# A change to a kernel

A Trainium2 kernel in raw Bass. Each change is traced through the code before it is run; then its result is given, and at the end why.

## The inputs

From the reference program:

~~~python
D_MODEL = 1024
BATCH = 1
SEQ = 512
DEPTH = 2
HEAD_DIM = 64
N_HEADS_A = D_MODEL // (2 * HEAD_DIM)
N_KV_GROUPS = 2
HEADS_PER_GROUP = N_HEADS_A // N_KV_GROUPS
A_WIDTH = N_HEADS_A * HEAD_DIM
KV_WIDTH = N_KV_GROUPS * HEAD_DIM
ROPE_DIM = HEAD_DIM // 4
ROPE_THETA = 500000.0
CMP_BLOCK = 32
CMP_STRIDE = 16
CMP_HIDDEN = 2 * HEAD_DIM
SEL_BLOCK = 64
SEL_TOPK = 16
WINDOW = 512
Q_CHUNK = 128
N_BRANCH = 3
CONV_WIDTH = 3
B_WIDTH = D_MODEL - A_WIDTH
P_IN = A_WIDTH + 6 * KV_WIDTH + N_BRANCH * N_HEADS_A + 3 * B_WIDTH
POOL_WINDOWS = (2, 4, 8, 16)
POOL_GROUP = D_MODEL // len(POOL_WINDOWS)
D_FF = 2816
N_EVEN = (DEPTH + 1) // 2
N_ODD = DEPTH // 2
EPS = 1e-6
NEG = -1e30
kernel_name = 'hybrid_nsa_shortconv_pool_macaron'
_drawn_inputs = setup_inputs
def setup_inputs(seed: int = 0) -> dict:
    key = jax.random.key(seed)
    ks = jax.random.split(key, 20)
    f32 = jnp.float32
    def nrm(k, shape, fan_in):
        return jax.random.normal(k, shape, f32) * (fan_in ** -0.5)
    def gain(k, shape):
        return 1.0 + 0.02 * jax.random.normal(k, shape, f32)
    x = jax.random.normal(ks[0], (BATCH, SEQ, D_MODEL), f32)
    positions = jnp.broadcast_to(jnp.arange(SEQ, dtype=jnp.int32), (BATCH, SEQ))
    return {
        'x': x,
        'positions': positions,
        'ffn_norm': gain(ks[1], (DEPTH, 2, D_MODEL)),
        'ffn_w_gate': nrm(ks[2], (DEPTH, 2, D_MODEL, D_FF), D_MODEL),
        'ffn_w_up': nrm(ks[3], (DEPTH, 2, D_MODEL, D_FF), D_MODEL),
        'ffn_w_down': nrm(ks[4], (DEPTH, 2, D_FF, D_MODEL), D_FF),
        'mix_norm': gain(ks[5], (DEPTH, D_MODEL)),
        'hyb_w_in': nrm(ks[6], (N_EVEN, D_MODEL, P_IN), D_MODEL),
        'hyb_q_norm': gain(ks[7], (N_EVEN, HEAD_DIM)),
        'hyb_k_norm': gain(ks[8], (N_EVEN, N_BRANCH, HEAD_DIM)),
        'hyb_cmp_pos': 0.02 * jax.random.normal(ks[9], (N_EVEN, 2, CMP_BLOCK, HEAD_DIM), f32),
        'hyb_cmp_w1': nrm(ks[10], (N_EVEN, 2, CMP_BLOCK * HEAD_DIM, CMP_HIDDEN), CMP_BLOCK * HEAD_DIM),
        'hyb_cmp_w2': nrm(ks[11], (N_EVEN, 2, CMP_HIDDEN, HEAD_DIM), CMP_HIDDEN),
        'hyb_conv_w': nrm(ks[12], (N_EVEN, CONV_WIDTH, B_WIDTH), CONV_WIDTH),
        'hyb_w_out': nrm(ks[13], (N_EVEN, A_WIDTH + B_WIDTH, D_MODEL), A_WIDTH + B_WIDTH),
        'pool_w': nrm(ks[14], (N_ODD, len(POOL_WINDOWS), POOL_GROUP, POOL_GROUP), POOL_GROUP),
        'pool_scale': 0.5 + 0.05 * jax.random.normal(ks[15], (N_ODD, D_MODEL), f32),
    }
def setup_inputs(seed=0):
    import zlib
    import numpy as np
    out = dict(_drawn_inputs(seed))
    spreads = {}
    factors = {'ffn_norm': 3.444,
     'hyb_q_norm': 8.0,
     'hyb_k_norm': 8.0,
     'hyb_cmp_pos': 8.0,
     'pool_scale': 8.0}
    for name, (base, spread) in spreads.items():
        noise = np.random.default_rng([zlib.crc32(name.encode()), seed]).standard_normal(out[name].shape)
        drawn = base * np.exp(spread * noise) if base else spread * noise
        out[name] = jnp.asarray(drawn.astype(out[name].dtype))
    for name, factor in factors.items():
        out[name] = (out[name] * factor).astype(out[name].dtype)
    return out
~~~

## The kernel

This version passes the check below. Parts that the changes do not touch are left out, as marked.

~~~python
from contextlib import ExitStack
import numpy as np
import concourse.bass as bass
from concourse import mybir
F32 = mybir.dt.float32
F32R = mybir.dt.float32r
BF16 = mybir.dt.bfloat16
I32 = mybir.dt.int32
ALU = mybir.AluOpType
ACT = mybir.ActivationFunctionType
AX_X = mybir.AxisListType.X
P = 128
# ... lines 13 to 22 left out
NCP = 32
# ... lines 24 to 74 left out
def shape_constants():
# ... lines 76 to 88 left out
    n = np.arange(NCP)
    for q in range(NQ):
        bad = (16 * n[None, :] + 31 > q * P + r[:, None]) | (n[None, :] >= NC)
        c[:, C_CMASK + q * NCP:C_CMASK + (q + 1) * NCP] = np.where(bad, NEG, 0.0)
# ... lines 93 to 105 left out
        rest -= part
    return out + [float(np.float32(rest))]
PI_PARTS = circle_parts()
ROUND = 1.5 * 2.0 ** 23
def at_least(eng, sem, value):
    if isinstance(value, int) and value <= 0:
        return
    eng.wait_ge(sem, value)
def build(nc, A, out):
    with ExitStack() as ctx:
        def sb(name, shape, dt=F32, where=ctx):
            return where.enter_context(nc.sbuf_tensor(name, shape, dt))
        def sem(name):
            return ctx.enter_context(nc.semaphore(name))
        consts = sb("consts", [P, N_CONST])
        ident_b = sb("ident_b", [P, P], BF16)
        ones_r = sb("ones_r", [P, P], F32R)
        mask_b = sb("mask_b", [P, P + NQ * NCP], BF16)
        cols = sb("cols", [P, N_ROWS])
        x_t = sb("x_t", [P, KD * T])
        with ExitStack() as before_output:
            xg_hi = sb("xg_hi", [P, KD * T], F32R, before_output)
        out_rows = sb("out_rows", [P, NQ, D])
        xg_lo = sb("xg_lo", [P, KD * T], F32R)
        raw = sb("raw", [P, 4, KH2 * P])
        w_hi = sb("w_hi", [P, 2, KH2 * P], F32R)
        w_lo = sb("w_lo", [P, 2, KH2 * P], F32R)
        with ExitStack() as at_sums:
            ss_parts = sb("ss_parts", [P, 2, T], F32R, at_sums)
        work = sb("work", [P, 2, T])
        scratch = sb("scratch", [P, 4, T])
        work2, sq, ss, ms = (scratch[:, i, :] for i in range(4))
        rstd = sb("rstd", [P, T])
        cos_t = sb("cos_t", [P, TE])
        sin_t = sb("sin_t", [P, TE])
        w2_raw = sb("w2_raw", [P, 2, 2, DH])
        half = sb("half", [P, 1])
        token = sb("token", [P, 80])
        sums_t, root_t, rstd_t, one_col, eps_q_col = (token[:, a:b] for a, b in ((0, 8), (8, 12), (12, 16), (16, 17), (17, 18)))
        ang, turns, step_ = sin_t[:, 0:T], cos_t[:, 0:T], ss[:, :]
        eps_col = sb("eps_col", [P, 1])
        with ExitStack() as once:
            x_in = sb("x_in", [P, NQ, D], F32, once)
            rows = sb("rows", [N_ROWS, P], F32, once)
            pos_i = sb("pos_i", [1, T], I32, once)
            pos_f = sb("pos_f", [1, T], F32, once)
        with ExitStack() as ffn_ctx:
            act_hi = sb("act_hi", [P, KF * T], F32R, ffn_ctx)
            act_lo = sb("act_lo", [P, KF * T], F32R, ffn_ctx)
        with ExitStack() as mix_ctx:
            def mb(name, shape, dt=F32):
# ... lines 157 to 163 stand in the diff
            ob_lo = mb("ob_lo", [P, 4 * T], F32R)
            prob = mb("prob", [P, 2, PW])
            prob_c = mb("prob_c", [P, NQ, NCP])
            ptc = mb("ptc", [P, 2, T])
            vt = mb("vt", [P, T])
            gate = mb("gate", [P, 2, NQ * 24])
            with ExitStack() as before_attention:
                def eb(name, shape, dt=F32):
                    return sb(name, shape, dt, before_attention)
                m1 = eb("m1", [P, T])
                hid = eb("hid", [P, 2, 2, DH])
                hid_hi = eb("hid_hi", [P, 2, DH], F32R)
                hid_lo = eb("hid_lo", [P, 2, DH], F32R)
                w2_hi = eb("w2_hi", [P, 2, P], F32R)
                w2_lo = eb("w2_lo", [P, 2, P], F32R)
                kcv = eb("kcv", [P, 2, DH])
                kcm = eb("kcm", [P, 2, DH])
                w1_raw = eb("w1_raw", [P, 2, 2, KD * P])
            pt_even = mb("pt_even", [P, 2, 2, 2, P])
            pt_odd = mb("pt_odd", [P, 2, 4, 2, P])
            o_hi = mb("o_hi", [P, 4 * T], F32R)
# ... lines 185 to 190 stand in the diff
        ps_s = ctx.enter_context(nc.psum_tensor("ps_s", [P, 4, T], F32))
        ps_y = ctx.enter_context(nc.psum_tensor("ps_y", [P, 2, T], F32))
        ps_stat = ctx.enter_context(nc.psum_tensor("ps_stat", [P, T], F32))
        ps_aux = ctx.enter_context(nc.psum_tensor("ps_aux", [P, T], F32))
        raw_landed = [sem(f"raw_landed{i}") for i in range(4)]
        const_landed = sem("const_landed")
        gains_landed = sem("gains_landed")
        rows_landed = sem("rows_landed")
        w2_landed = sem("w2_landed")
        w1_landed = [sem(f"w1_landed{c}") for c in range(2)]
        compressed_by = sem("compressed_by")
        x_landed = [sem(f"x_landed{i}") for i in range(2 * NQ)]
        ident_landed = sem("ident_landed")
        token_sq = sem("token_sq")
        token_rstd = sem("token_rstd")
        diag_ready = sem("diag_ready")
        hi_ready = sem("hi_ready")
        lo_ready = sem("lo_ready")
        unit_done = sem("unit_done")
        rows_turned = sem("rows_turned")
        x_turned = sem("x_turned")
        consts_cast = sem("consts_cast")
        x_ready = sem("x_ready")
        xg_hi_ready = sem("xg_hi_ready")
        xg_lo_ready = sem("xg_lo_ready")
        sq_ready = sem("sq_ready")
        ss_step = sem("ss_step")
        ss_hi_ready = sem("ss_hi_ready")
        ss_lo_ready = sem("ss_lo_ready")
        stat_done = sem("stat_done")
        ms_ready = sem("ms_ready")
        root_ready = sem("root_ready")
        gate_scaled = sem("gate_scaled")
        up_scaled = sem("up_scaled")
        silu_ready = sem("silu_ready")
        a_ready = sem("a_ready")
        act_hi_ready = sem("act_hi_ready")
        act_lo_ready = sem("act_lo_ready")
        aux_done = sem("aux_done")
        aux_free = sem("aux_free")
        pos_ready = sem("pos_ready")
        pool_step = sem("pool_step")
        pos_landed = sem("pos_landed")
        pair_step = sem("pair_step")
        odd_ready = sem("odd_ready")
        sum_step = sem("sum_step")
        conv_step = sem("conv_step")
        turn_ready = sem("turn_ready")
        trig_ready = sem("trig_ready")
        mix_zeroed = sem("mix_zeroed")
# ... lines 241 to 246 left out
        blk_step = sem("blk_step")
        w2_hi_ready = sem("w2_hi_ready")
        w2_lo_ready = sem("w2_lo_ready")
        gelu_in = sem("gelu_in")
        gelu_tanh = sem("gelu_tanh")
        hid_ready = sem("hid_ready")
        hid_hi_ready = sem("hid_hi_ready")
        hid_lo_ready = sem("hid_lo_ready")
        gate_exp = sem("gate_exp")
        ob_ready = sem("ob_ready")
        ob_hi_ready = sem("ob_hi_ready")
        ob_lo_ready = sem("ob_lo_ready")
        qk_done = sem("qk_done")
        negmax_ready = sem("negmax_ready")
        exp_done = sem("exp_done")
        scale_ready = sem("scale_ready")
        pt_done = sem("pt_done")
        c_qk_done = sem("c_qk_done")
        c_max_step = sem("c_max_step")
        c_shifted = sem("c_shifted")
        c_total_step = sem("c_total_step")
        c_exp_done = sem("c_exp_done")
        c_sum_step = sem("c_sum_step")
        c_scale_ready = sem("c_scale_ready")
        c_p_scaled = sem("c_p_scaled")
        c_pt_done = sem("c_pt_done")
        c_pt_ready = sem("c_pt_ready")
        pt_by_act = sem("pt_by_act")
        pt_by_dve = sem("pt_by_dve")
        pv_done = sem("pv_done")
        o_hi_ready = sem("o_hi_ready")
        o_lo_ready = sem("o_lo_ready")
        band_landed = sem("band_landed")
        z_done = sem("z_done")
        z_by_act = sem("z_by_act")
        z_by_dve = sem("z_by_dve")
        band_done = sem("band_done")
        out_turned = sem("out_turned")
        out_copied = sem("out_copied")
        out_stored = sem("out_stored")
        ident = consts[:, C_ID:C_ID + P]
        ones = consts[:, C_ONE:C_ONE + P]
        block_ones = consts[:, C_BLK:C_BLK + P]
        rot = consts[:, C_ROT:C_ROT + P]
        freq = consts[:, C_FREQ:C_FREQ + 1]
        def tile_of(tensor, d):
            return tensor[:, bass.ds(d * T, T)]
        turned_banks = [ps_y[:, 0, :], ps_y[:, 1, :], ps_stat[:, :], ps_s[:, 3, :], ps_s[:, 1, :], ps_aux[:, :],
                        ps_y[:, 0, :], ps_y[:, 1, :]]
        squared_tokens = [work[:, 0, :], work[:, 1, :], *(scratch[:, i, :] for i in range(4)), rstd[:, :], cos_t[:, 0:T]]
        def square_of(d):
# ... lines 298 to 303 stand in the diff
            if s % 4 < 2:
                return prob[:, s % 4, :]
            return scratch[:, 2 * (s % 4) - 4:2 * (s % 4) - 2, :].rearrange("p b k -> p (b k)")
        def f32(ap):
            return ap.bitcast(F32)
        late_banks = [ps_stat[:, :], ps_y[:, 0, :], ps_y[:, 1, :], ps_aux[:, :]]
        z_banks = [[ps_s[:, b, :] for b in range(NQ)], late_banks]
        band_banks = [ps_s[:, 1, :], ps_s[:, 2, :], ps_s[:, 3, :], ps_aux[:, :], ps_stat[:, :], ps_y[:, 0, :], ps_y[:, 1, :],
                      ps_s[:, 1, :]]
        def band(g, b):
            width = min(T, b * P + P - 1 + WINDOWS[g]) - b * P
            if b:
                return consts[:, C_BAND + BAND_AT[g]:C_BAND + BAND_AT[g] + width]
            if g < 3:
                return cos_t[:, BAND_AT[g]:BAND_AT[g] + width]
            return sin_t[:, 0:width]
        block = ctx.enter_context(nc.Block())
        @block.sync
        def _(sp):
            def load_x(h):
                for q in range(NQ):
                    sp.dma_start(x_in[:, q, h * T:(h + 1) * T],
                                 A["x"][0, q * P:(q + 1) * P, h * T:(h + 1) * T]).then_inc(x_landed[NQ * h + q], 16)
            def load(n, i, *parts):
                at_least(sp, lo_ready, n - 3 + 4 * i)
                for dst, src in parts:
                    sp.dma_start(dst, src).then_inc(raw_landed[n % 4], 16)
            def slot(n, blocks=KD):
                return raw[:, n % 4, 0:blocks * P].rearrange("p (k f) -> p k f", f=P)
            def blocks_of(w):
                return w.rearrange("(k p) f -> p k f", p=P)
            def load_up(ffn, i, units=range(4)):
                for u in units:
                    n, f = U_FFN[ffn] + u, 2 * i + u // 2
                    w = A["ffn_w_up" if u % 2 else "ffn_w_gate"][ffn // 2, ffn % 2]
                    load(n, i, (slot(n), blocks_of(w[:, bass.ds(f * P, P)])))
            def load_down(ffn, i):
                for u in range(4):
                    n, d, h = U_FFN[ffn] + 2 * KF + u, 2 * i + u // 2, u % 2
                    w = A["ffn_w_down"][ffn // 2, ffn % 2]
                    load(n, i, (slot(n, KH2), blocks_of(w[h * KH2 * P:(h + 1) * KH2 * P, bass.ds(d * P, P)])))
            def load_vectors():
                sp.dma_start(consts[:, P:N_CONST], A["consts"][:, P:N_CONST]).then_inc(const_landed, 16)
                sp.dma_start(rows[R_MIX:R_PSC, :], A["mix_norm"].rearrange("l (k p) -> (l k) p", p=P)).then_inc(rows_landed, 16)
                sp.dma_start(rows[R_PSC:R_CONV, :], A["pool_scale"].rearrange("l (k p) -> (l k) p", p=P)).then_inc(rows_landed, 16)
                sp.dma_start(rows[R_CONV:R_QN, :], A["hyb_conv_w"].rearrange("l i (k p) -> (l i k) p", p=P)).then_inc(rows_landed, 16)
                for g in range(2):
                    sp.dma_start(rows[R_QN:R_KN, g * DH:(g + 1) * DH], A["hyb_q_norm"]).then_inc(rows_landed, 16)
                    sp.dma_start(rows[R_KN:R_POS, g * DH:(g + 1) * DH], A["hyb_k_norm"][0]).then_inc(rows_landed, 16)
                sp.dma_start(rows[R_POS:N_ROWS, :], A["hyb_cmp_pos"].rearrange("l c (j e) d -> (l c j) (e d)", e=2)).then_inc(rows_landed, 16)
# ... lines 354 to 420 left out
        def _(pe):
            mm = nc.tensor.matmul
            def three(bank, hi, lo, x_hi, x_lo, first, last, **kw):
                mm(bank, hi, x_hi, start=first, stop=False, **kw)
                mm(bank, hi, x_lo, start=False, stop=False, **kw)
                return mm(bank, lo, x_hi, start=False, stop=last, **kw)
            def stat(index, weights, source, cols_=T):
                at_least(pe, ms_ready, index)
                mm(ps_stat[:, 0:cols_], weights, source, start=True, stop=True).then_inc(stat_done, 1)
            def total_stat(version):
                pe.wait_ge(ss_lo_ready, SUMS_OF[version])
                at_least(pe, ms_ready, STATS.index(f"x{version}"))
# ... lines 433 to 451 left out
            def unit(n, i, bank, x_hi, x_lo, k0=0, first=True, last=True, version=None, midway=None):
                pe.wait_ge(lo_ready, n + 1 + 4 * i)
                for k in range(BLOCKS[n]):
# ... lines 455 to 458 left out
                    last_mm = three(bank, w_hi[:, n % 2, k * P:(k + 1) * P], w_lo[:, n % 2, k * P:(k + 1) * P],
                                    tile_of(x_hi, k0 + k), tile_of(x_lo, k0 + k),
                                    first and k == 0, last and k == BLOCKS[n] - 1)
                last_mm.then_inc(unit_done, 1)
            def up(ffn, version, i, peeled):
                for u in range(4):
                    n, f = U_FFN[ffn] + u, 2 * i + u // 2
                    at_least(pe, up_scaled if u % 2 else gate_scaled, KF * ffn + f - 1)
# ... lines 467 to 514 left out
            def down(ffn, version_out, i, leaving=False):
                for u in range(4):
# ... lines 517 to 520 left out
                    unit(n, i, ps_y[:, u // 2, :], act_hi, act_lo, k0=h * KH2, first=(h == 0), last=(h == 1))
# ... lines 522 to 524 left out
            def leave(d):
                pe.wait_ge(x_ready, KD * 6 + d + 1)
                at_least(pe, out_copied, d - 3)
# ... lines 528 to 542 left out
            def turn_x(q, tiles):
                pe.wait_ge(x_landed[NQ * (tiles[0] // 4) + q], 16)
                for d in tiles:
# ... lines 546 to 549 left out
                    turned = nc.tensor.transpose(turned_banks[d][:, q * P:(q + 1) * P], x_in[:, q, d * P:(d + 1) * P], ident)
                    if q == NQ - 1:
                        turned.then_inc(x_turned, 1)
# ... lines 553 to 557 left out
            def project(n, i, p, **kw):
                at_least(pe, proj_scaled, p - 3 + 4 * i)
                unit(n, i, ps_y[:, 0, :] if p == LAST_P else ps_s[:, p % 4, :], xg_hi, xg_lo, **kw)
# ... lines 561 to 577 left out
            def compress(c):
# ... lines 579 to 582 left out
                for h in range(2):
                    for k in range(KD):
                        at = c * 2 * T + (h * KD + k) * 2 * NCP
                        last_mm = mm(ps_s[:, p % 4, 0:2 * NCP], w1_raw[:, c, h, k * P:(k + 1) * P], qf[:, at:at + 2 * NCP],
# ... lines 587 to 618 left out
                project_four(0, i)
            aux_start("w2")
            pe.wait_ge(w2_lo_ready, 1)
            for c in range(2):
                pe.wait_ge(hid_lo_ready, c + 1)
                last_mm = three(ps_aux[:, c * 2 * NCP:(c + 1) * 2 * NCP], w2_hi[:, c, :], w2_lo[:, c, :],
                                hid_hi[:, c, :], hid_lo[:, c, :], True, True)
            last_mm.then_inc(aux_done, 1)
            def kc_stat():
                pe.wait_ge(head_sq, head_tiles("kc"))
                pe.wait_ge(ms_ready, STATS.index("kc"))
                mm(ps_stat[:, 0:2 * NCP], block_ones, kcm[:, 0, :], start=True, stop=True).then_inc(stat_done, 1)
            def kc_rotate():
                aux_start("rot_kc")
                pe.wait_ge(gained, head_tiles("kc"))
                mm(ps_aux[:, 0:2 * NCP], rot, kcv[:, 0, :], start=True, stop=True).then_inc(aux_done, 1)
            def vc_turn():
                aux_start("t_vc")
                for g in range(2):
                    t = nc.tensor.transpose(ps_aux[0:NCP, g * DH:(g + 1) * DH], kcv[0:DH, 1, g * NCP:(g + 1) * NCP],
                                            ident[0:DH, 0:DH])
                t.then_inc(aux_done, 1)
            def scores(j, s):
                j, s = j + s // 8, s % 8
                br, c = s // 4, s % 4
                width = (c + 1) * P
                if s == 0:
                    pe.wait_ge(rope_ready, head_tiles("q3" if j == 3 else "kc"))
                at_least(pe, exp_done, 8 * j + s - 1)
                for g in range(2):
                    bank = ps_s[:, 2 * (s % 2) + g, :]
                    mm(bank[:, c * P:width], ident_b[:, :], mask_b[:, 0:P], start=True, stop=False, skip_group_check=True)
                for g in range(2):
                    rows_ = slice(g * DH, (g + 1) * DH)
                    last_mm = mm(ps_s[:, 2 * (s % 2) + g, 0:width], qf[rows_, j * T + c * P:j * T + (c + 1) * P],
                                 keys[rows_, br, 0:width], start=False, stop=True, skip_group_check=True)
                last_mm.then_inc(qk_done, 1)
            def scores_c(j, g):
                at_least(pe, c_pt_ready, 2 * j + g)
                rows_ = slice(g * DH, (g + 1) * DH)
                mm(ps_stat[:, 0:NQ * NCP], ident_b[:, :], mask_b[:, P:P + NQ * NCP], start=True, stop=False)
                for c in range(NQ):
                    last_mm = mm(ps_stat[:, c * NCP:(c + 1) * NCP], qf[rows_, j * T + c * P:j * T + (c + 1) * P],
                                 keys_c[rows_, g * NCP:(g + 1) * NCP], start=False, stop=c == NQ - 1)
                last_mm.then_inc(c_qk_done, 1)
            def turn_c(j, g):
                pe.wait_ge(c_p_scaled, 2 * j + g + 1)
                for c in range(NQ):
                    t = nc.tensor.transpose(ps_stat[0:NCP, c * P:(c + 1) * P], prob_c[:, c, :], ident)
                t.then_inc(c_pt_done, 1)
            def turn(j, s):
# ... lines 670 to 676 stand in the diff
                    t.then_inc(pt_done, 1)
# ... lines 678 to 684 stand in the diff
                probs = turned(half_of)
                def values_of(g, k):
                    return v_t[:, br, k * P + g * DH:k * P + (g + 1) * DH]
                if br == 0:
                    at_least(pe, o_lo_ready, 2 * j + half_of - 1)
                for k in range(2 * half_of + 1):
                    for g in range(2):
                        mm(heads[g], values_of(g, k), probs[:, g, k, :, :], start=pair == 0 and k == 0, stop=False,
                           skip_group_check=True)
                k = 2 * half_of + 1
                for g in range(2):
                    last_mm = mm(heads[g][:, P:2 * P], values_of(g, k), probs[:, g, k, 1, :], start=False, stop=False,
                                 skip_group_check=True)
                if br == 1:
                    pe.wait_ge(c_pt_ready, 2 * j + 2)
                    for g in range(2):
                        last_mm = mm(heads[g], vc_t[:, g * DH:(g + 1) * DH], ptc[:, g, queries], start=False, stop=True,
                                     skip_group_check=True)
                last_mm.then_inc(pv_done, 1)
            def attend(j, first=False, last=False):
                for s in range(8):
                    if not (last and s + 2 >= 8):
                        scores(j, s + 2)
                    if s % 2 and not (first and s == 1):
                        values(j, (s - 3) // 2)
                    if s in (2, 6):
                        turn_c(j, s // 4)
                    turn(j, s)
                    if s in (3, 7) and not (last and s == 7):
                        scores_c(j + s // 7, 1 - s // 7)
            def first_scores():
                pe.wait_ge(proj_scaled, LAST_P)
                pe.wait_ge(ms_ready, STATS.index("q3") + 1)
                pe.wait_ge(consts_cast, 2)
                scores(0, 0)
                scores_c(0, 0)
                scores(0, 1)
            project_four(3, 0, (kc_stat, kc_rotate, vc_turn))
            pe.wait_ge(proj_scaled, LAST_P + 1)
            pe.wait_ge(aux_free, len(AUX))
            attend(0, first=True)
            for j in (1, 2):
                attend(j)
            attend(3, last=True)
            def from_conv(d):
                n = U_OUT + d
                at_least(pe, x_ready, KD * 2 + d - 1 if d > 1 else 0)
                pe.wait_ge(lo_ready, n + 1)
                for k in range(4, KD):
                    three(ps_s[:, 2 + d % 2, :], w_hi[:, n % 2, k * P:(k + 1) * P], w_lo[:, n % 2, k * P:(k + 1) * P],
                          tile_of(ob_hi, k - 4), tile_of(ob_lo, k - 4), k == 4, False)
            def from_attention(d):
                n = U_OUT + d
                for k in range(4):
                    last_mm = three(ps_s[:, 2 + d % 2, :], w_hi[:, n % 2, k * P:(k + 1) * P],
                                    w_lo[:, n % 2, k * P:(k + 1) * P],
                                    tile_of(o_hi, k), tile_of(o_lo, k), False, k == 3)
                last_mm.then_inc(unit_done, 1)
            from_conv(0)
            values(3, 3)
            from_conv(1)
            pe.wait_ge(o_lo_ready, 8)
# ... lines 747 to 753 left out
            def last_down(n, d, h):
# ... lines 755 to 757 left out
                unit(n, 0, ps_y[:, d % 2, :], act_hi, act_lo, k0=h * KH2, first=h == 0, last=h == 1)
# ... lines 759 to 825 left out
        def _(act):
            def copy(dst, src):
                return nc.scalar.copy(dst, src)
            def split(n, i=0):
                at_least(act, unit_done, n - 1 + 4 * i)
                act.wait_ge(raw_landed[n % 4], landed_by(n) + 16 * DMAS[n] * i)
                copy(w_hi[:, n % 2, 0:BLOCKS[n] * P], raw[:, n % 4, 0:BLOCKS[n] * P]).then_inc(hi_ready, 1)
# ... lines 833 to 835 left out
            def take_x(version, d, gain, odd=None):
                at_least(act, ss_step, KD * version + d - 1)
# ... lines 838 to 842 left out
            def sums_high(version):
                act.wait_ge(ss_step, KD * (version + 1))
                copy(ss_parts[:, 0, :], ss[:, :]).then_inc(ss_hi_ready, 1)
            def root(name, width, cols_=T, i=0):
                index = STATS.index(name) + i
                act.wait_ge(stat_done, index + 1)
                at_least(act, root_ready, index)
# ... lines 850 to 852 left out
            def up(ffn, b, i, first=False):
                for u in range(4):
# ... lines 855 to 863 left out
                    else:
                        act.wait_ge(a_ready, KF * ffn + f + 1)
                        copy(tile_of(act_hi, f), work[:, u // 2, :]).then_inc(act_hi_ready, 1)
            def down(ffn, version_out, gain, b, i, last=False):
# ... lines 868 to 914 left out
            def rope_tables():
                act.wait_ge(const_landed, 16)
                copy(ones_r[:, :], ones)
                copy(ident_b[:, :], ident).then_inc(consts_cast, 1)
                copy(mask_b[:, :], consts[:, C_MASK:C_CMASK + NQ * NCP]).then_inc(consts_cast, 1)
# ... lines 920 to 944 left out
            def odd_keys(c):
# ... lines 946 to 948 left out
                copy(e[DH:P, :, 0:T - 1], e[0:DH, :, 1:T]).then_inc(odd_ready, 1)
            def take_values(br):
                act.wait_ge(aux_done, AUX.index("t_vs") + br + 1)
                copy(v_t[:, br, :], ps_aux[:, :]).then_inc(aux_free, 1)
# ... lines 953 to 955 left out
            def split_hidden(c):
                act.wait_ge(hid_ready, c + 1)
                copy(hid_hi[:, c, :], hid[:, 0, c, :]).then_inc(hid_hi_ready, 1)
# ... lines 959 to 962 left out
            def take_values_c():
                act.wait_ge(aux_done, AUX.index("t_vc") + 1)
                copy(vc_t[0:NCP, :], ps_aux[0:NCP, 0:P]).then_inc(aux_free, 1)
# ... lines 966 to 976 left out
            copy(w2_hi[:, :, :], w2_raw[:, :, :, :].rearrange("p c g d -> p c (g d)")).then_inc(w2_hi_ready, 1)
# ... lines 978 to 984 left out
            split(U_LOOP + 1)
            take_values(1)
            act.wait_ge(aux_done, AUX.index("t_gates") + 1)
            nc.scalar.activation(gate[:, 0, :], ps_aux[:, 0:NQ * 24], ACT.Exp, scale=-1.0).then_inc(gate_exp, 1)
            tanh(0)
            split_hidden(0)
            tanh(1)
            split_hidden(1)
            def project_four(b, i):
                for u in range(4):
                    n = U_LOOP + 4 * b + u
                    if u == 2 and b:
                        take_values_c()
                    if u == 1:
                        root("q3" if b else "q0", DH, i=i)
                    if u == 0:
                        if b:
                            root("kc", DH, 2 * NCP)
                        act.wait_ge(proj_scaled, 10 + 4 * b + 4 * i)
                        square("q3" if b else "q0", sq[:, :], work[:, 0, :], i)
                    if not (u == 3 and b):
                        split(n + 2, i)
                    if u == 3 and b:
                        nc.scalar.preload_act_table(ACT.Exp)
                        exps(0, 0)
                        exps_c(0, 0)
                        exps(0, 1)
                    if u == 3 and not b:
                        convolved_high(i, work2[:, :])
            def convolved_high(j, at):
                act.wait_ge(ob_ready, j + 1)
                copy(tile_of(ob_hi, j), at).then_inc(ob_hi_ready, 1)
            with act.Fori(0, 3) as i:
                project_four(0, i)
            def exps(j, s):
                j, s = j + s // 8, s % 8
                c = s % 4
                width = (c + 1) * P
                act.wait_ge(negmax_ready, 8 * j + s + 1)
                for g in range(2):
                    last = nc.scalar.activation(prob_of(s)[:, g * T:g * T + width], ps_s[:, 2 * (s % 2) + g, 0:width],
                                                ACT.Exp, bias=small[:, s % 2, g:g + 1],
                                                accum_out=small[:, s % 2, 2 + g:3 + g])
                last.then_inc(exp_done, 1)
            def exps_c(j, g):
                act.wait_ge(c_shifted, 2 * j + g + 1)
                nc.scalar.activation(prob_c[:, :, :], prob_c[:, :, :], ACT.Exp).then_inc(c_exp_done, 1)
            def take_c(j, g):
                act.wait_ge(c_pt_done, 2 * j + g + 1)
                copy(ptc[0:NCP, g, :], ps_stat[0:NCP, :]).then_inc(c_pt_ready, 1)
            def take_probs(j, s):
# ... lines 1036 to 1044 stand in the diff
                copy(o_hi[:, at:at + 2 * P], ps_aux[:, half_of * 2 * P:(half_of + 1) * 2 * P]).then_inc(o_hi_ready, 1)
            def attend(j, first=False, last=False):
                for s in range(8):
                    if s in (0, 2) and not first:
                        split_output(j - 1, s // 2)
                    if not (first and s == 0):
                        take_probs(j, s - 1)
                    if not (last and s == 7) and not (first and s == 0):
                        exps(j, s + 1)
                    if first and s == 1:
                        convolved_high(3, work[:, 0, :])
                    if s in (2, 6):
                        take_c(j, s // 4)
                    if s in (0, 4) and not (first and s == 0):
                        exps_c(j, s // 4)
                    if first and s == 3:
                        split(U_OUT + 1)
            kc_square()
            project_four(3, 0)
            attend(0, first=True)
            for j in (1, 2):
                attend(j)
            attend(3, last=True)
            split_output(3, 0)
            take_probs(3, 7)
            split_output(3, 1)
            for d in range(KD):
                split(U_OUT + d + 2)
                take_x(2, d, R_FFN + 8)
            run_ffn(1, 2, 3, R_FFN + 16)
            run_ffn(2, 3, 4, R_MIX + KD)
            def scale_tokens(half, b):
                nc.scalar.activation(z_t[:, b, half * T:(half + 1) * T], z_banks[half][b], ACT.Copy,
                                     scale=rstd_t[:, b:b + 1]).then_inc(z_by_act, 1)
            def pooled(d):
                act.wait_ge(x_ready, KD * 5 + d + 1)
                xg_high(d, R_FFN + 24)
                nc.scalar.activation(sq_tiles[:, d, :], tile_of(x_t, d), ACT.Square).then_inc(sq_ready, 1)
            split(U_TAIL + 2)
            split(U_TAIL + 3)
            take_x(4, KD - 2, R_MIX + KD)
            split(U_TAIL + 4)
            split(U_TAIL + 5)
            nc.scalar.preload_act_table(ACT.Sqrt)
            split(U_TAIL + 6)
            split(U_TAIL + 7)
            act.wait_ge(ss_step, KD * 4 + KD - 2)
            act.wait_ge(x_ready, KD * 4 + KD)
            nc.scalar.activation(square_of(KD - 1), tile_of(x_t, KD - 1), ACT.Square).then_inc(sq_ready, 1)
            xg_high(KD - 1, R_MIX + KD)
            act.wait_ge(stat_done, STATS.index("x4") + 1)
# ... lines 1096 to 1108 left out
        def _(dve):
# ... lines 1110 to 1125 left out
            def invert(name, dst, cols_=T, i=0):
                if name[0] != "x":
                    at_least(dve, gained, head_tiles(name) - 1 + i)
# ... lines 1129 to 1163 left out
            def down(ffn, version_out, gain, b, i):
                for u in range(4):
# ... lines 1166 to 1168 left out
                    if u % 2:
                        dve.wait_ge(unit_done, n + 1 + 4 * i)
                        stt(tile_of(x_t, d), ps_y[:, u // 2, :], 0.5, tile_of(x_t, d), ALU.mult,
# ... lines 1172 to 1184 left out
            def first_rstd():
# ... lines 1186 to 1194 left out
                for q in range(NQ):
                    last = ts(work2[:, q * P:(q + 1) * P], ident, rstd_t[:, q:q + 1], None, ALU.mult)
                last.then_inc(diag_ready, 1)
# ... lines 1198 to 1246 left out
            def scaled(n, p, dst, src_rows=slice(0, P), i=0):
                dve.wait_ge(unit_done, n + 1 + 4 * i)
                bank = ps_y[:, 0, :] if p == LAST_P else ps_s[:, p % 4, :]
# ... lines 1250 to 1266 left out
            def gelu_argument(c):
# ... lines 1268 to 1270 left out
                tt(x, ps_s[:, p % 4, 0:2 * NCP], ones[:, 0:2 * NCP], ALU.mult).then_inc(proj_scaled, 1)
# ... lines 1272 to 1375 left out
            def compressed():
                dve.wait_ge(aux_done, AUX.index("w2") + 1)
                tt(kcv[:, :, :].rearrange("p a b -> p (a b)"), ps_aux[:, 0:4 * NCP], ones[:, :],
                   ALU.mult).then_inc(aux_free, 1)
            def kc_norm():
                invert("kc", ss[:, 0:2 * NCP], 2 * NCP)
                gain_and_norm("kc", R_KN, kcv[:, 0, :], 2 * NCP)
            def kc_rope():
                dve.wait_ge(aux_done, AUX.index("rot_kc") + 1)
                dve.wait_ge(m1_ready, head_tiles("kc"))
                kc = kcv[:, 0, :]
                for g in range(2):
                    part = slice(g * NCP, (g + 1) * NCP)
                    s_at = sin_t[:, :].rearrange("p (n e) -> p n e", e=16)[:, 1:NCP + 1, 15]
                    last = tt(kc[:, part], ps_aux[:, part], s_at, ALU.mult)
                    if g == 0:
                        last.then_inc(dve_step, 1)
                        steps[0] += 1
                last.then_inc(aux_free, 1)
                dve.wait_ge(dve_step, steps[0])
                dve.wait_ge(aux_free, AUX.index("rot_kc") + 1)
                tt(keys_c[:, :], kc, kcm[:, 1, :], ALU.add).then_inc(rope_ready, 1)
            def maxima(j, s):
                j, s = j + s // 8, s % 8
                width = (s % 4 + 1) * P
                m = small[:, s % 2, :]
                dve.wait_ge(qk_done, 8 * j + s + 1)
                nc.vector.reduce_max(m[:, 0:2], ps_s[:, 2 * (s % 2):2 * (s % 2) + 2, 0:width], AX_X,
                                     negate=True).then_inc(negmax_ready, 1)
            def maxima_c(j, g):
                dve.wait_ge(c_qk_done, 2 * j + g + 1)
                nc.vector.reduce_max(small_c[:, 4, :], ps_stat[:, 0:NQ * NCP].rearrange("p (c n) -> p c n", n=NCP),
                                     AX_X).then_inc(c_max_step, 1)
                dve.wait_ge(c_max_step, 2 * j + g + 1)
                tt(prob_c[:, :, :], ps_stat[:, 0:NQ * NCP].rearrange("p (c n) -> p c n", n=NCP),
                   small_c[:, 4, :].unsqueeze(2).to_broadcast([P, NQ, NCP]), ALU.subtract).then_inc(c_shifted, 1)
            def scales_c(j, g):
                dve.wait_ge(c_exp_done, 2 * j + g + 1)
                nc.vector.reduce_sum(small_c[:, 1, :], prob_c[:, :, :], AX_X).then_inc(c_total_step, 1)
                dve.wait_ge(c_total_step, 2 * j + g + 1)
                nc.vector.reciprocal(small_c[:, 2, :], small_c[:, 1, :]).then_inc(c_sum_step, 1)
                dve.wait_ge(c_sum_step, 2 * j + g + 1)
                gates_c = gate[:, 1, :].rearrange("p (c x) -> p c x", c=NQ)[:, :, bass.ds(j * 3 + g * 12, 1)]
                tt(small_c[:, 3, :].unsqueeze(2), small_c[:, 2, :].unsqueeze(2), gates_c, ALU.mult).then_inc(c_scale_ready, 1)
            def scales(j, s):
                of, c = s // 4, s % 4
                m = small[:, s % 2, :]
                dve.wait_ge(exp_done, 8 * j + s + 1)
                nc.vector.reciprocal(m[:, 4:6], m[:, 2:4]).then_inc(sum_step, 1)
                dve.wait_ge(sum_step, 8 * j + s + 1)
                for g in range(2):
                    p, at = prob_of(s)[:, g * T:g * T + (c + 1) * P], j * 3 + c * 24 + g * 12 + 1 + of
                    last = ts(p, p, m[:, 4 + g:5 + g], gate[:, 1, at:at + 1], ALU.mult, ALU.mult)
                last.then_inc(scale_ready, 1)
# ... lines 1430 to 1435 stand in the diff
            def output_low(j, half_of):
                dve.wait_ge(o_hi_ready, 2 * j + half_of + 1)
                at = j * T + half_of * 2 * P
                tt(o_lo[:, at:at + 2 * P], ps_aux[:, half_of * 2 * P:(half_of + 1) * 2 * P], f32(o_hi[:, at:at + 2 * P]),
                   ALU.subtract).then_inc(o_lo_ready, 1)
            def attend(j, first=False, last=False):
                for s in range(8):
                    if not (last and s == 7) and not (first and s == 0):
                        maxima(j, s + 1)
                    if not (first and s == 0):
                        scales(j, s)
                    if first and s == 1:
                        convolved(3, 0, 3, LAST_P, work[:, 0, :])
                    if first and s == 2:
                        convolved_low(3, work[:, 0, :])
                    if s in (0, 2) and not first:
                        output_low(j - 1, s // 2)
                    if not (first and s == 0):
                        take_probs(j, s - 1)
                    if s in (0, 4) and not (first and s == 0):
                        maxima_c(j, s // 4)
                    if s in (1, 5) and not (first and s == 1):
                        scales_c(j, s // 4)
                    if first and s == 3:
                        split(U_OUT + 1)
            compressed()
            project_four(3, 0, {0: kc_norm, 1: kc_rope})
            scales_c(0, 0)
            attend(0, first=True)
            for j in (1, 2):
                attend(j)
            attend(3, last=True)
            output_low(3, 0)
            take_probs(3, 7)
            output_low(3, 1)
            for d in range(KD):
                split(U_OUT + d + 2)
                dve.wait_ge(unit_done, U_OUT + d + 1)
                tt(tile_of(x_t, d), ps_s[:, 2 + d % 2, :], tile_of(x_t, d), ALU.add).then_inc(x_ready, 1)
                xg_low(2, d, R_FFN + 8)
            run_ffn(1, 2, 3, R_FFN + 16)
            run_ffn(2, 3, 4, R_MIX + KD)
            def add_down(n, d):
                dve.wait_ge(unit_done, n + 1)
                stt(tile_of(x_t, d), ps_y[:, d % 2, :], 0.5, tile_of(x_t, d), ALU.mult, ALU.add).then_inc(x_ready, 1)
            def scale_tokens(half, b):
                ts(z_t[:, b, half * T:(half + 1) * T], z_banks[half][b], rstd_t[:, b:b + 1], None,
                   ALU.mult).then_inc(z_by_dve, 1)
            def add_pooled(d):
                dve.wait_ge(band_done, d + 1)
                stt(tile_of(x_t, d), band_banks[d], cols[:, R_PSC + d:R_PSC + d + 1], tile_of(x_t, d), ALU.mult,
# ... lines 1487 to 1519 left out
        def _(pool):
# ... lines 1521 to 1527 left out
            def sums(version, tiles=KD):
                for d in range(tiles):
                    pool.wait_ge(sq_ready, KD * (version - 1) + d + 1)
                    if d == 0:
                        at_least(pool, stat_done, STATS.index(f"x{version}"))
# ... lines 1533 to 1536 left out
            def cosine(name, slot_, i=0):
                pool.wait_ge(gained, head_tiles(name) + i)
                at_least(pool, rope_ready, head_tiles(name) - 1 + i)
# ... lines 1540 to 1555 left out
            def blocks(c):
# ... lines 1557 to 1559 left out
                dst = qf[:, c * 2 * T:(c + 1) * 2 * T].rearrange("p (j g n) -> p g j n", g=2, n=NCP)
                for g in range(2):
                    for a in range(2):
                        at = R_POS + 16 * c + 8 * a
                        tt(dst[:, g, 8 * a:8 * a + 8, :], e[:, g, :, a:a + NCP, 0],
                           cols[:, at:at + 8].unsqueeze(2).to_broadcast([P, 8, NCP]), ALU.add).then_inc(blk_step, 1)
# ... lines 1566 to 1572 left out
            for g in range(2):
                part = slice(g * NCP, (g + 1) * NCP)
                c_at = cos_t[:, :].rearrange("p (n e) -> p n e", e=16)[:, 1:NCP + 1, 15]
                last = tt(kcm[:, 1, part], kcv[:, 0, part], c_at, ALU.mult)
            last.then_inc(m1_ready, 1)
            cosine("q3", 0)
            with pool.Fori(0, 8) as head:
                pool.wait_ge(c_scale_ready, head + 1)
                tt(prob_c[:, :, :], prob_c[:, :, :], small_c[:, 3, :].unsqueeze(2).to_broadcast([P, NQ, NCP]),
# ... lines 1582 to 1599 left out
~~~

## The check

Each version is built for the chip and then run in the instruction-level simulator with its race detector on. The run must end, and the outputs must be finite and agree with the reference within bounds. A version can fail by a data race, a semaphore race, a deadlock, NaN or inf, wrong values, a read of memory that it has not written, or a refusal by the build. The simulator fills memory that was never written with NaN and refuses most reads of bytes that still belong to an earlier tile. The race detector takes semaphore waits and drains, with what follows from them, as order. Queue order serves between TensorE's matmuls and transposes, except in the row-tile case below; on another engine it does not order a compute instruction's write after an earlier compute instruction's read, whatever the distance. It also counts as data races, when nothing orders them, two engines on one PSUM bank and 32-partition quadrant, reads included; two matmuls from different row tiles of one tiling mode into one bank and quadrant; and two Pool instructions in which different Q7 cores both read or both write the same 16 partitions, the cores being counted from each operand's start partition. A wait on an engine's compute instruction covers its earlier compute instructions. Most reads of SBUF or PSUM bytes last written under another tensor's name are refused, padding included.

## Change 1, to the kernel above

~~~diff
--- before.py
+++ after.py
@@ -157,7 +157,6 @@
                 return sb(name, shape, dt, mix_ctx)
             qf = mb("qf", [P, NQ * T])
             keys = mb("keys", [P, 2, T])
-            keys_c = mb("keys_c", [P, 2 * NCP])
             v_t = mb("v_t", [P, 2, NQ * P])
             vc_t = mb("vc_t", [P, P])
             ob_hi = mb("ob_hi", [P, 4 * T], F32R)
@@ -185,6 +184,7 @@
             o_lo = mb("o_lo", [P, 4 * T], F32R)
             small = mb("small", [P, 2, 10])
             small_c = mb("small_c", [P, 5, NQ])
+            keys_c = mb("keys_c", [P, 2 * NCP])
         with ExitStack() as pool_ctx:
             z_t = sb("z_t", [P, NQ, D], F32, pool_ctx)
             sq_tiles = sb("sq_tiles", [P, KD, T], F32, pool_ctx)
@@ -298,6 +298,8 @@
             return scratch[:, 1 - d % 2, :]
         def head_tiles(name):
             return STATS.index(name) - STATS.index("ks") + 1
+        def wide_steps(j, s):
+            return 4 * j + 2 * (s // 4) + max(s % 4 - 2, 0)
         def turned(slot_):
             return pt_odd[:, :, :, :, :] if slot_ else pt_even[:, :, :, :, :]
         def prob_of(s):
@@ -670,7 +672,9 @@
                 c = s % 4
                 pe.wait_ge(scale_ready, 8 * j + s + 1)
                 for g in range(2):
-                    at_least(pe, pt_by_dve if g else pt_by_act, 8 * j + s)
+                    if g:
+                        at_least(pe, pt_by_dve, wide_steps(j, s))
+                    at_least(pe, pt_by_act, 8 * j + s)
                     for k in range(c + 1):
                         at = g * T + k * P
                         t = nc.tensor.transpose(ps_y[:, g, k * P:(k + 1) * P], prob_of(s)[:, at:at + P], ident)
@@ -678,7 +682,7 @@
             def values(j, pair):
                 j, pair = j + pair // 4, pair % 4
                 pe.wait_ge(pt_by_act, 8 * j + 2 * pair + 2)
-                pe.wait_ge(pt_by_dve, 8 * j + 2 * pair + 2)
+                at_least(pe, pt_by_dve, wide_steps(j, 2 * pair + 2))
                 br, half_of = pair // 2, pair % 2
                 queries = slice(half_of * 2 * P, (half_of + 1) * 2 * P)
                 heads = [ps_aux[g * DH:(g + 1) * DH, queries] for g in range(2)]
@@ -1036,9 +1040,11 @@
                 j, s = j + s // 8, s % 8
                 c = s % 4
                 pair = s // 2
-                act.wait_ge(pt_done, 16 * j + 2 * s + 1)
-                copy(turned(pair % 2)[:, 0, 0:c + 1, c % 2, :],
-                     ps_y[:, 0, 0:(c + 1) * P].rearrange("p (k q) -> p k q", q=P)).then_inc(pt_by_act, 1)
+                both = c < 2
+                act.wait_ge(pt_done, 16 * j + 2 * s + 1 + both)
+                last = copy(turned(pair % 2)[:, 0:1 + both, 0:c + 1, c % 2, :],
+                            ps_y[:, 0:1 + both, 0:(c + 1) * P].rearrange("p g (k q) -> p g k q", q=P))
+                last.then_inc(pt_by_act, 1)
             def split_output(j, half_of):
                 act.wait_ge(pv_done, 4 * j + half_of + 3)
                 at = j * T + half_of * 2 * P
@@ -1430,6 +1436,8 @@
             def take_probs(j, s):
                 j, s = j + s // 8, s % 8
                 c, pair = s % 4, s // 2
+                if c < 2:
+                    return
                 dve.wait_ge(pt_done, 16 * j + 2 * s + 2)
                 nc.vector.tensor_copy(turned(pair % 2)[:, 1, 0:c + 1, c % 2, :],
                                       ps_y[:, 1, 0:(c + 1) * P].rearrange("p (k q) -> p k q", q=P)).then_inc(pt_by_dve, 1)
~~~

### Trace

1. The hunks in order.
   - Allocation: `keys_c` (64 fp32, 256 B per partition) moves from after `keys` to after `small_c`.
   - Helper: `wide_steps(j, s)` is added.
   - PE `turn`: the bank-1 wait becomes `pt_by_dve >= wide_steps(j, s)` plus `pt_by_act >= 8j+s`.
   - PE `values`: the `pt_by_dve` target changes to `wide_steps(j, 2*pair+2)`.
   - ACT `take_probs`: for c < 2 it copies both groups, from both `ps_y` banks, and waits for one more `pt_done`.
   - DVE `take_probs`: it returns at once for c < 2.

2. Placement of `keys_c`. From the start of `before_attention`, the later tensors take `pt_even` 4096, `pt_odd` 8192, `o_hi` 8192, `o_lo` 8192, `small` 80 and `small_c` 80, which is 28832 B. The `before_attention` tensors take 2048+1024+512+512+1024+1024+512+512+16384 = 23552 B. Does `keys_c` share bytes with `kcv` or `kcm`, which `kc_rope` reads while it writes `keys_c`? It starts above 23552, so it does not. The tensors between shift together by 256 B, so their overlaps with `before_attention` keep their relative places. `tt(keys_c[:, :], kc, kcm[:, 1, :], ALU.add)` writes all 64 columns under that name before `scores_c` reads them. `first_scores` does not name that wait directly, but `scores(0, 0)` waits on `rope_ready` for `kc` first. Total space does not grow.

3. Counts. DVE now increments `pt_by_dve` at s = 2, 3, 6, 7. `wide_steps(0, 2)` = 0, (0, 3) = 1, (0, 4) = 2, (0, 6) = 2, (0, 7) = 3, (0, 8) = 4, (3, 8) = 16. The total is 16 over four j, so every target is reachable. ACT still increments `pt_by_act` once per s. `pt_done` rises by two per s, and ACT at c < 2 waits for 16j+2s+2, which turn(j, s) reaches by itself. No cycle appears, and each semaphore keeps one incrementing engine.

4. Operands of the wider copy. At c = 1 the destination is `pt_even[:, 0:2, 0:2, 1, :]`, three free dimensions, and the source is `ps_y[:, 0:2, 0:256]` with group, k and q dimensions. Both are [128, 2, 2, 128]. At c = 2 the slice `0:1` keeps a size-1 group dimension on both sides. The read spans two PSUM banks; the Trainium skill states that TRN2 allows reading several PSUM banks with one instruction. The fp32 write goes to SBUF. Legal.

5. Bank `ps_y[:, 1, :]` reuse. Before turn(j, 1) the last reader is ACT at s = 0, covered by `pt_by_act >= 8j+1`. Before turn(j, 3) it is DVE at s = 2, covered by 4j+1. Before turn(j, 4) it is DVE at s = 3, covered by 4j+2. Before turn(j, 0), j > 0, it is DVE at (j-1, 7), covered by 4j. Closed.

6. `pt_even` reuse. Slots with c < 2 are pairs 0 and 2, so they always land in `pt_even`. values(j, 0) is queued before turn(j, 3); ACT rewrites `pt_even` at (j, 4) only after `pt_done` of turn(j, 4). A wait on a PE instruction covers earlier ones, so the reads are finished. The bytes of `hid`, `hid_hi` and `hid_lo` under group 1 were last read for the `w2` matmuls, also earlier on PE. Closed.

7. DVE's own `small` columns. DVE loses its `pt_done` wait at c < 2. Can `reciprocal(m[:, 4:6], ...)` at s overtake `ts` reading the same columns at s-2? The wait on `sum_step` in scales(s-1) covers all DVE instructions before that reciprocal, `ts` of s-2 included. Closed.

8. What else did the old `pt_by_dve` wait in `values` cover? Take j = 1. DVE iteration s = 0 runs maxima(1, 1), scales(1, 0), output_low(0, 0), take_probs(0, 7). Iteration s = 2 runs maxima(1, 3), scales(1, 2), output_low(0, 1), take_probs(1, 1). `output_low(0, 1)` reads `ps_aux[:, 256:512]`. `ps_aux` is [P, 512] fp32, exactly one 2 KiB bank.
   PE at s = 3 runs scores(1, 5), values(1, 0), turn(1, 3). values(1, 0) writes `heads[g]`, which is `ps_aux[0:64, 0:256]` and `ps_aux[64:128, 0:256]`: the same bank and all four quadrants.
   The old target was `pt_by_dve >= 10`, met by take_probs(1, 1), which follows output_low(0, 1) on DVE. The new target is `wide_steps(1, 2)` = 4, met by take_probs(0, 7) in DVE iteration 0, two iterations before output_low(0, 1).

9. Does another wait order that pair? The candidates on PE up to values(1, 0):
   - `at_least(pe, o_lo_ready, 2 * j + half_of - 1)` gives 1, which is output_low(0, 0) only; output_low(0, 1) makes 2.
   - `pt_by_act >= 10`: ACT take_probs(1, 1) follows split_output(0, 1) and waits on PE's `pt_done`. That orders the ACT read of `ps_aux`, not the DVE read, which starts only after `o_hi_ready`.
   - turn(1, 2) waits `scale_ready >= 11`, which is scales(1, 2), queued before output_low(0, 1).
   - scores(1, 5) waits `exp_done >= 12`, which is exps(1, 3). That needs `negmax_ready >= 12`, maxima(1, 3), also before output_low(0, 1).
   - turn_c(1, 0) waits `c_p_scaled >= 3`, fed by scales_c(1, 0) in DVE iteration 1.
   The first DVE increment visible to PE after output_low(0, 1), other than `o_lo_ready` 2 itself, is now maxima(1, 4) in iteration 3. It reaches PE through exps(1, 4) and scores(1, 6), after values(1, 0). Nothing orders the pair. The same gap recurs at j = 2 and 3.

10. Does the neighbouring case hold? values(j-1, 3) writes the half-1 columns while output_low(j-1, 0) reads half 0. Its target 4(j-1)+4 is met by take_probs(j-1, 7), which follows output_low(j-1, 0) in iteration 0. Closed. values(j, 1) waits `o_lo_ready >= 2j`, which covers output_low(j-1, 1), but comes a pair too late for values(j, 0).

11. Weighing. The columns differ, so values could stay right on some schedules, but the Trainium skill says TensorE writing and VectorE reading one bank and quadrant at the same time collide whatever the address. The check counts that as a data race when no wait separates them. Counts, shapes, the `keys_c` move and the `pt_even` hazards all close. The forecast is a race on the `ps_aux` bank between PE values(1, 0) and DVE output_low(0, 1), because the DVE increment that ordered them has been removed.

Verdict before the run: it fails with a data race (chance of passing: 5 in 100).

### Result

The version failed with a data race.

~~~text
PsumBankConflict: PSUM bank conflict (core 0): PE WRITE(ps_aux) and the earlier DVE READ(ps_aux) both use PSUM bank 7, partitions 0-31, and nothing orders them: the earlier instruction is DVE instruction #385 and engine PE is only synchronized with DVE instructions through #384.
Prior Instruction I-6156 : DVE TensorTensor wait:S[o_hi_ready]>=2 out=[dt.float32r@o_lo_set+256:[[2048, 128], [1, 256]]] in=[dt.float32@ps_aux_set+256:[[512, 128], [1, 256]], dt.float32@o_hi_set+256:[[2048, 128], [1, 256]]] op=AluOpType.subtract  update:S[o_lo_ready]++1
Current Instruction I-1819 :  PE Matmult wait:S[o_lo_ready]>=1 out=[dt.float32@ps_aux_set:[[512, 64], [1, 256]]] in=[dt.float32@pt_even_set:[[1024, 128], [1, 256]], dt.float32@v_t_set:[[1024, 128], [1, 64]]] start_tensor_calc=True stop_tensor_calc=False tile_size=(128, 64) tile_position=(0, 0) 
~~~

## Trying a fix

Steps 8 and 9 found this fault: DVE I-6156 is output_low(0, 1), reading ps_aux[:, 256:512]; PE I-1819 is values(1, 0), whose wait S[o_lo_ready]>=1 covers only output_low(0, 0). The repair must supply o_lo_ready >= 2j before the first matmul of values(j, 0).

~~~diff
--- before.py
+++ after.py
@@ -691,5 +691,5 @@
                     return v_t[:, br, k * P + g * DH:k * P + (g + 1) * DH]
                 if br == 0:
-                    at_least(pe, o_lo_ready, 2 * j + half_of - 1)
+                    at_least(pe, o_lo_ready, 2 * j)
                 for k in range(2 * half_of + 1):
                     for g in range(2):
~~~

Both pairs of branch 0 now wait for both halves of head j-1, which orders output_low(j-1, 1) before values(j, 0) at j = 1, 2 and 3. The new risk is a deadlock, but output_low(j-1, 1) needs split_output(j-1, 1), which needs values(j-1, 3), queued on PE two iterations earlier, and scales(j, 2), also fed earlier. values(j, 1) keeps its target of 2j. The remaining risk is a hidden fault around left-out lines, and it seems small. Chance of passing: 92 in 100.

The patched version passed the check.

The run confirms that a target of 2j removes the reported race and that no deadlock follows in the simulator; the patched version was not run on a chip. The patch cures the fault. Pair 1 keeps its old target, so only pair 0's target changes. It rules out the overlap of values(j, 0) with output_low(j-1, 1), which is the race itself and which the kernel before the change ruled out too. The try says that the repair must supply `o_lo_ready >= 2j`; that is too strict, since a wait before values(j, 0) for the increment of a DVE compute instruction that follows output_low(j-1, 1), and that does not itself need values(j, 0), orders the pair too, as the old `pt_by_dve` wait did. The whole change is kept.

## Why change 1 failed

The rule is one PSUM bank and 32-partition quadrant, whatever the columns; the check applies it and the Trainium skill's PSUM page states it. Before the change, `pe.wait_ge(pt_by_dve, 8 * j + 2 * pair + 2)` supplied the order, because take_probs(j, 1) follows output_low(j-1, 1) on DVE. By that page a chip would be harmed whenever the two accesses overlap: an error status and mostly wrong read data (not run).

The trace in hindsight. The forecast was right. Steps 8 and 9 decided it, and the message's #384 against #385 agrees with step 9's `scale_ready >= 11`. Step 9 passes over two waits when it looks for the next DVE order: turn(1, 3) waits for `scale_ready >= 12` and for `pt_by_dve >= 5`, and reaches PE before scores(1, 6). It too comes after values(1, 0), so the conclusion holds. Step 6 leans on left-out lines where it says who last read `hid`: the printed `w2` matmuls take `hid_hi` and `hid_lo`, and the low half of the split is not shown. Step 6 checks the reuse of `pt_even` at (j, 4) but not at (j+1, 0), where values(j, 2) is queued on PE before turn(j+1, 0). The patched version keeps the wide copy, the `keys_c` move and `wide_steps`, so those doubts of steps 2 to 7 are settled for the simulator.

To carry over. When a copy and its semaphore increment are taken off an engine and a wait's target is lowered to match, list the earlier instructions of that engine which the old increment also ordered, and look for another wait that orders each of them. Compare what they read or write in SBUF by bytes, and in PSUM by bank and quadrant, not by column.
